# A change to a kernel

A Trainium2 kernel in raw Bass. Each change is traced through the code before it is run; then its result is given, and at the end why.

## The inputs

From the reference program:

~~~python
D_MODEL = 1024
BATCH = 1
SEQ = 512
DEPTH = 2
DEC_BATCH = 8
DEC_SEQ = 1
PAST_LEN = 2048
PAGE_SIZE = 128
N_MIXERS = 2
N_MLA_LAYERS = (DEPTH + 1) // 2
N_POOL_LAYERS = DEPTH // 2
EPS = 1e-6
N_HEADS = 8
QK_NOPE_DIM = 128
QK_ROPE_DIM = 64
V_HEAD_DIM = 128
Q_LORA_RANK = 384
KV_LORA_RANK = 256
CACHE_ROW = KV_LORA_RANK + QK_ROPE_DIM
ROPE_THETA = 10000.0
ATTN_SCALE = (QK_NOPE_DIM + QK_ROPE_DIM) ** -0.5
Q_BLOCK = 128
POOL_WINDOWS = (2, 4, 8, 16)
POOL_GROUPS = len(POOL_WINDOWS)
POOL_GROUP_DIM = D_MODEL // POOL_GROUPS
POOL_STATE_LEN = max(POOL_WINDOWS) - 1
PEER_HEADS = 8
PEER_N_KEYS = 128
PEER_N_EXPERTS = PEER_N_KEYS * PEER_N_KEYS
PEER_TOPK = 16
PEER_QUERY_DIM = 256
PEER_HALF = PEER_QUERY_DIM // 2
PEER_BLOCK = 128
PAGE_POOL_NUM = 5
PAGE_POOL_DEN = 4
kernel_name = 'hybrid_mla_pool_peer_adaln_step'
~~~

The reference program's inputs, by name, type and shape:

~~~text
x_prompt: float32 [1, 512, 1024]
x_sample: float32 [8, 1, 1024]
c_prompt: float32 [1, 1024]
c_sample: float32 [8, 1024]
cache_mla: float32 [1, 160, 128, 320]
state_pool: float32 [1, 8, 15, 1024]
page_table: int32 [8, 16]
norm_mix: float32 [2, 1024]
norm_ffn: float32 [2, 1024]
w_ada: float32 [2, 1024, 6144]
b_ada: float32 [2, 6144]
w_mla_in: float32 [1, 1024, 704]
g_q_lat: float32 [1, 384]
g_kv_lat: float32 [1, 256]
w_uq: float32 [1, 384, 1536]
w_uk: float32 [1, 256, 8, 128]
w_uv: float32 [1, 256, 8, 128]
g_qn_nope: float32 [1, 128]
g_qn_rope: float32 [1, 64]
g_kn_nope: float32 [1, 128]
g_kn_rope: float32 [1, 64]
w_mla_out: float32 [1, 1024, 1024]
w_pool: float32 [1, 4, 256, 256]
pool_scale: float32 [1, 1024]
w_peer_q: float32 [2, 1024, 2048]
peer_subkeys: float32 [2, 8, 2, 128, 128]
peer_u: float32 [2, 16384, 1024]
peer_v: float32 [2, 16384, 1024]
~~~

## The kernel

This version passes the check below. Parts that the changes do not touch are left out, as marked.

~~~python
from contextlib import ExitStack
import numpy as np
import concourse.bass as bass
from concourse import mybir
F32 = mybir.dt.float32
U32 = mybir.dt.uint32
I32 = mybir.dt.int32
ALU = mybir.AluOpType
ACT = mybir.ActivationFunctionType
AX_X = mybir.AxisListType.X
P = 128
D = 1024
# ... lines 13 to 35 left out
TOPK = 16
PEER_HALF = 128
NQ = PH * 2
KK = PH * TOPK
# ... lines 40 to 42 left out
SLOTS = 8
HALF = P // 2
SROWS = PH * NS
WK = DC * 2 * NK + 2 * NK
ADA = 6 * D
def shape_constants():
    inv = (10000.0 ** (-np.arange(0, ROPE, 2) / ROPE)).astype(np.float32)
    pos = np.concatenate([np.arange(SEQ), np.full(NS, PAST)]).astype(np.float32)
    ang = (pos[:, None] * inv[None, :]).astype(np.float32)
    cos, sin = np.cos(ang).astype(np.float32), np.sin(ang).astype(np.float32)
    rot = np.zeros((P, NT + 1, 2, ROPE), np.float32)
    for t in range(NT + 1):
        n = P if t < NT else NS
        rot[:n, t, 0] = np.tile(cos[t * P:t * P + n], 2)
        rot[:n, t, 1] = np.tile(sin[t * P:t * P + n], 2)
    i = np.arange(P)
    small = np.concatenate([
        np.eye(P), np.where(i[None, :] <= i[:, None], 0.0, NEG),
        (i[None, :SROWS] % NS == i[:, None]), (i[:, None] % NS == np.arange(NS)[None, :]),
        np.tile(np.arange(TOPK), (P, 1)), (i[:, None] % HALF == np.arange(HALF)[None, :]),
    ], axis=1).astype(np.float32)
    band = np.zeros((P, 4, 4, P), np.float32)
    for g, w in enumerate(WINDOWS):
        near = (i[:, None] <= i[None, :]) & (i[:, None] > i[None, :] - w)
        band[:, 0, g] = near / np.minimum(i + 1, w)[None, :] - np.eye(P)
        band[:, 1, g] = near / w - np.eye(P)
        band[:, 2, g] = (i[:, None] - P > i[None, :] - w) / w
        r = np.arange(NS * STATE)
        band[:NS * STATE, 3, g, :NS] = ((r[:, None] // STATE == np.arange(NS)) & (r[:, None] % STATE >= STATE - (w - 1))) / w
        band[:NS, 3, g, NS:2 * NS] = np.eye(NS) * (1.0 / w - 1.0)
    return {"rot": rot.reshape(P, -1), "small": small, "band": band.reshape(P, -1)}
def decoder_step(nc, T, O):
    ctx = ExitStack()
    with ctx:
        def sb(name, shape, dt=F32):
            return ctx.enter_context(nc.sbuf_tensor(name, shape, dt))
        sems = {}
        def sem(name):
            if name not in sems:
# ... lines 82 to 88 stand in the diff
        mod_mix = sb("mod_mix", [P, 3, D])
        mod_smp = sb("mod_smp", [P, 3, D])
        hT = sb("hT", [P, DC * P])
        hbuf = sb("hbuf", [P, 3, D])
        work = sb("work", [P, W])
        small = sb("small", [P, 2 * P + SROWS + NS + TOPK + HALF])
        tiny = sb("tiny", [P, 64])
        newton = sb("newton", [P, 48])
        ones = sb("ones", [P, P])
        ident = small[:, 0:P]
        causal = small[:, P:2 * P]
        sel = small[:, 2 * P:2 * P + SROWS]
        selT = small[:, 2 * P + SROWS:2 * P + SROWS + NS]
        iota = small[:, 2 * P + SROWS + NS:2 * P + SROWS + NS + TOPK]
        fold = small[:, 2 * P + SROWS + NS + TOPK:2 * P + SROWS + NS + TOPK + HALF]
        pos = [0]
        def region(base, size, total):
            o = pos[0]
            pos[0] += size
            assert pos[0] <= total, (pos[0], total)
            return base[:, o:o + size]
        w_in = region(big, DC * ZW, 16384).rearrange("p (c n) -> p c n", c=DC)
        w_uq = region(big, QLC * NH * QH, 16384).rearrange("p (c n) -> p c n", c=QLC)
        w_uk_at = pos[0]
        w_uk = region(big, KLC * NH * NOPE, 16384).rearrange("p (c n) -> p c n", c=KLC)
        w_uv = region(big, KLC * NH * VD, 16384).rearrange("p (c n) -> p c n", c=KLC)
        w_ukT_at = pos[0]
        w_ukT = region(big, NH * KL, 16384).rearrange("p (h n) -> p h n", h=NH)
        w_ada = big[:, :].rearrange("p (s c n) -> p s c n", s=4, c=DC)
        w_out = ring[:, :, :]
        pos[0] = 0
        knT = region(work, NH * SEQ, W).rearrange("p (h n) -> p h n", h=NH)
        krT = region(work, SEQ, W)
        rows = region(work, (NT + 1) * ROW, W).rearrange("p (t n) -> p t n", t=NT + 1)
        latT = region(work, KLC * P, W).rearrange("p (c n) -> p c n", c=KLC)
        cqT = region(work, QLC * P, W).rearrange("p (c n) -> p c n", c=QLC)
        pT_odd = region(work, ZW, W)
        qs = region(work, NH * QH, W)
        qnT = region(work, NH * P, W)
        qrT = region(work, NH * P, W)
        pT = [region(work, SEQ, W), pT_odd[:, 0:SEQ]]
        ctxT = [region(work, KLC * P, W), cqT[:, 0:KLC, :].rearrange("p c n -> p (c n)")]
        rot = sb("rot", [P, 2, ROPE])
        spare = mod_smp[:, :, :].rearrange("p m n -> p (m n)")
        gain_all = spare[:, 0:ZW + QH + NOPE]
        sq = spare[:, ZW + QH + NOPE:ZW + QH + NOPE + NH * QH]
        ks = hbuf[:, 1, :]
        z = hbuf[:, 0, 0:ZW]
        oT = hbuf[:, 2, :]
        probs = hT[:, :].rearrange("p (b n) -> p b n", b=2)
        PGRP = 4
        keep = sb("keep", [P, 256])
        own_dram = nc.dram_tensor("own_scores", (NS, NH), F32, kind="Internal").ap()
        cact = hbuf[:, 2, 0:DC * NC].rearrange("p (c n) -> p c n", c=DC)
        ada_stage = work[0:NC, W - D:W].rearrange("p (b n) -> p b n", b=2)
        def ada_bias(l):
            return work[0:NC, 0:ADA] if l == 0 else ring[0:NC, 0:6, :].rearrange("p a n -> p (a n)")
        q_abs = keep[:, 0:128].rearrange("p (c m) -> p c m", c=KLC)
        q_rot = keep[0:ROPE, 128:192]
        s_own = keep[0:1, 192:256]
        pos[0] = 0
        mod_ffn = region(work, 3 * D, W).rearrange("p (m n) -> p m n", m=3)
        h_keep = region(work, D, W)
        gain = h_keep
        diag = region(work, 2 * GRP * HALF, W).rearrange("p (b j n) -> p b j n", b=2, j=GRP)
        chosen = region(work, 2 * 2 * TOPK, W).rearrange("p (a k s) -> p a k s", a=2, k=2)
        work_slot = region(work, 2 * D, W)
        cached_all = region(work, 13 * ROW, W)
        cached_own = region(work, KL, W)
        mod_row = cached_all[:, 0:3 * D].rearrange("p (m n) -> p m n", m=3)
        gain_row = cached_all[:, 3 * D:4 * D]
        cached = [cached_all[:, g * ROW:(g + 1) * ROW] for g in range(13)]
        cached += [mod_smp[:, 2, g * ROW:(g + 1) * ROW] for g in range(3)]
        expert = [region(work, KK, W).bitcast(U32) for _ in range(NT)]
        gate = [region(work, KK, W) for _ in range(NT)]
        expert_s = region(work, TOPK, W).bitcast(U32)
# ... lines 165 to 177 stand in the diff
        pos[0] = 0
        wk = [region(big, WK, 16384) for _ in range(2)]
        band = big[:, 0:16 * P]
        w_pool = big[:, 16 * P:16 * P + DC * GD].rearrange("p (c n) -> p c n", c=DC)
        pos[0] = 2 * WK
        kss = region(big, NPG * NH, 16384)
        krn = region(big, NPG * NH, 16384)
        krt = region(big, NPG * NH, 16384)
        sc_s = region(big, (NPG + 1) * NH, 16384).rearrange("p (g h) -> p g h", g=NPG + 1)
        ps_s = region(big, (NPG + 1) * NH, 16384).rearrange("p (g h) -> p g h", g=NPG + 1)
# ... lines 188 to 193 stand in the diff
        mod_pool = big[:, pos[0]:pos[0] + 3 * D].rearrange("p (m n) -> p m n", m=3)
        gain_pool = big[:, pos[0] + 3 * D:pos[0] + 4 * D]
        hT2_all = region(big, DC * 2 * P, 16384)
        hT2 = hT2_all.rearrange("p (c n) -> p c n", c=DC)
        hTs = hT2_all[:, 0:DC * NS]
        q_diag = hT2_all[:, DC * NS:DC * NS + 2 * PH * SROWS]
        qT = region(big, 4 * P, 16384)
        sco = [region(big, 4 * NK, 16384) for _ in range(2)]
        cand = region(big, 2 * NK, 16384)
        hits = region(big, 2 * NK, 16384)
        cachedT = region(big, 3 * P, 16384)
        assert pos[0] <= w_uk_at
        slot = [big[:, w_uk_at + (i + 1) * 2 * D:w_uk_at + (i + 2) * 2 * D] for i in range(2)] + [work_slot]
        w_uv_late = wk[0][:, 0:KLC * NH * VD].rearrange("p (c n) -> p c n", c=KLC)
        w_out_late = [wk[(i + 1) % 2][:, 0:2 * D].rearrange("p (h n) -> p h n", h=2) for i in range(4)]
        ring_flat = ring[:, :, :].rearrange("p a n -> p (a n)")
        slot += [ring_flat[:, i * 2 * D:(i + 1) * 2 * D] for i in range(4)]
        hid_rep = mod_smp[:, 0:2, :]
        slot += [mod_mix[:, 0:2, :].rearrange("p a n -> p (a n)")]
        hid = [hbuf[:, 0, :], hbuf[:, 1, :], hbuf[:, 2, :], mod_mix[:, 2, :]]
        hid_s, hid_8 = hid[0], hid[1]
        state, pool_gain_s = hid[2], h_keep
        dT = hT
        pb = [ctx.enter_context(nc.psum_tensor(f"bank{i}", [P, 512], F32)) for i in range(8)]
        tokens = lambda t: P if t < NT else NS
        S0, S1 = 2 * NT, 2 * NT + 1
        order = [0, 1, 2, 3, 4, 5, 6, S0, 7, S1]
        TILE_TURNS, SMP_TURNS = KK // GRP, TOPK // GRP
        opens = {}
        at_turn = []
        for i_, n_ in enumerate(order):
            opens[n_] = len(at_turn)
            at_turn += [(i_, n_, k_) for k_ in range(TILE_TURNS if n_ < S0 else SMP_TURNS)]
        TURNS = len(at_turn)
        FIRST = -25
        rows_of = lambda n: P if n < S0 else SROWS
        outs_of = lambda n: P if n < S0 else NS
        layer_of = lambda n: (n // NT) if n < S0 else n - S0
# ... lines 232 to 244 stand in the diff
                ranks[smp_open[n_] + 34 + part_] = (n_, 0, part_)
        def rank_no(n, h):
            return n // 2 * 16 + h * 2 + n % 2 if n < S0 else 64 + n - S0
        norm_turn = {0: -24, 1: -23, 2: 40, 3: 41, 4: opens[2] + 8, 5: opens[2] + 10, 6: opens[4] + 8, 7: opens[4] + 10,
                     S0: smp_open[S0] + 2, S1: smp_open[S1] + 2}
        mix_at = {4: opens[2], 6: opens[4]}
        ybank = lambda i: pb[4:6]
        busy = set(range(41, 46))
        for n_ in range(1, S0):
            busy |= set(range(opens[n_] - 2, opens[n_] + 1))
        for n_ in mix_at:
            busy |= set(range(mix_at[n_] + 3, mix_at[n_] + 14))
        page_turn, tail = {}, {}
        t_ = 2
        for r_ in range(NS):
            for g_ in range(NPG):
                while t_ in busy or t_ + 1 in busy:
                    t_ += 1
                page_turn[t_] = (r_, g_)
                t_ += 2
            tail[r_] = t_
            t_ += 7
        out_turn = max(tail[NS - 1] + 7, head_turn(3, PH - 1) + 1)
        assert out_turn + 10 < smp_open[S0], out_turn
        page_at = {page_turn[k]: k for k in page_turn}
        rank_turn = {ranks[k][0:2]: k for k in ranks if ranks[k][2] == 3}
        def pages_till(t):
            return sum(1 for k in page_turn if k < t)
        def scores_till(t):
            return sum(1 for q in range(NT) for h in range(PH) if head_turn(q, h) - 3 < t)
        def choices_till(t):
            return sum(1 for k in ranks if ranks[k][2] == 3 and ranks[k][0] < S0 and k + 1 < t)
        def hiddens_till(t):
            return sum(1 for n in norm_turn if norm_turn[n] + 1 < t)
        mla_order = [NT] + list(range(NT))
        class Turns:
            def __init__(self, eng, own):
                self.eng, self.own, self.n, self.given = eng, own, {}, {}
            def next(self, name, unit=1, times=1):
# ... lines 284 to 300 left out
        def _(sp):
# ... lines 302 to 404 left out
            def turn(t):
                for q in range(NT):
                    for h in range(PH):
                        i = q * PH + h
                        if h >= 2 and t == head_turn(q, h - 2) - 2:
                            sp.wait_ge(sem("sco_ps"), i - 1)
                            load_head(q // 2, i, h)
                        if q and h < 2 and t == (40, opens[2] + 8, opens[4] + 8)[q - 1] + h:
                            sp.wait_ge(sem("sco_ps"), q * PH)
# ... lines 414 to 438 left out
                for n in mix_at:
                    if t == mix_at[n] - 2:
                        sp.wait_ge(sem("choice_set"), n // 2 * 2 * PH)
# ... lines 442 to 446 left out
                    sp.wait_ge(sem("sco_ps"), NT * PH)
# ... lines 448 to 457 left out
                        sp.wait_ge(sem("sco_ps"), n // 2 * PH)
# ... lines 459 to 494 left out
        def _(pe):
# ... lines 496 to 702 left out
                if n in (5, 7):
                    pe.wait_ge(sem("x_pooled"), n - 4)
                for g in range(4):
                    for a in range(2):
                        c = 2 * g + a
                        last = mm(pb[g // 2][0:m, g % 2 * GD:(g % 2 + 1) * GD], dT[:, c * m:(c + 1) * m], w_pool[:, c, :],
                                  start=(a == 0), stop=(a == 1))
                last.then_inc(sem("map_ps"), 1)
                if n % 2:
                    w.mark(pe.transpose(pb[2][0:1, 0:1], ident[0:1, 0:1], ident[0:1, 0:1]), "mix_w_free")
            def hidden_T(n):
                m = outs_of(n)
                w.next("h_ready")
                if n < S0:
                    if n:
                        pe.wait_ge(sem("hT2_ready"), n)
                    if pages_till(norm_turn[n] + 1):
                        pe.wait_ge(sem("k_squares1"), pages_till(norm_turn[n] + 1))
                    for c in range(DC):
                        last = pe.transpose(pb[2 + c // 4][:, c % 4 * P:(c % 4 + 1) * P], hid[n % 4][:, c * P:(c + 1) * P], ident)
                else:
                    for c in range(DC):
                        last = pe.transpose(pb[2][:, c * NS:(c + 1) * NS], hid_s[0:NS, c * P:(c + 1) * P], ident[0:NS, 0:NS])
                last.then_inc(sem("hT2_ps"), 1)
            def queries(q, h, side):
                i = q * PH + h
                if side == 0:
                    pe.wait_ge(sem(f"wk_in{i % 2}"), 16 * (i // 2 + 1))
                    if h == 0:
                        pe.wait_ge(sem("hT2_ready"), 2 * q + 2)
                    elif i:
                        pe.wait_ge(sem("qT_ready"), i)
                for c in range(DC):
                    last = mm(pb[0][:, side * 2 * P:(side + 1) * 2 * P], wk[i % 2][:, c * 2 * NK + side * NK:c * 2 * NK + (side + 1) * NK],
                              hT2[:, c, :], start=(c == 0), stop=(c == DC - 1), skip_group_check=True)
                if side:
                    last.then_inc(sem("qT_ps"), 1)
            def key_scores(q, h):
                i = q * PH + h
                pe.wait_ge(sem("qT_ready"), i + 1)
                if i:
                    pe.wait_ge(sem("sco_ready"), i)
                if choices_till(head_turn(q, h) - 3):
                    pe.wait_ge(sem("expert_set"), choices_till(head_turn(q, h) - 3))
                for a in range(2):
                    for side in range(2):
                        last = mm(pb[1][:, (2 * a + side) * NK:(2 * a + side + 1) * NK], qT[:, side * 2 * P + a * P:side * 2 * P + (a + 1) * P],
                                  wk[i % 2][:, DC * 2 * NK + side * NK:DC * 2 * NK + (side + 1) * NK], start=True, stop=True, skip_group_check=True)
                last.then_inc(sem("sco_ps"), 1)
            def sample_queries(n, h):
                i = NT * PH + (n - S0) * PH + h
                pe.wait_ge(sem(f"wk_in{i % 2}"), 16 * (i // 2 + 1))
                if h == 0:
                    pe.wait_ge(sem("hT2_ready"), n + 1)
                for side in range(2):
                    for c in range(DC):
                        last = mm(pb[0][:, side * NS:(side + 1) * NS], wk[i % 2][:, c * 2 * NK + side * NK:c * 2 * NK + (side + 1) * NK],
                                  hTs[:, c * NS:(c + 1) * NS], start=(c == 0), stop=(c == DC - 1), skip_group_check=True)
                last.then_inc(sem("smp_q_ps"), 1)
            def sample_scores(n, h):
                i = NT * PH + (n - S0) * PH + h
                pe.wait_ge(sem("smp_q_ready"), (n - S0) * PH + h + 1)
                if h == 0:
                    pe.wait_ge(sem("expert_set"), S0 * PH)
                for side in range(2):
                    last = mm(pb[1 + 2 * side][0:SROWS, 0:NK], q_diag[:, (side * PH + h) * SROWS:(side * PH + h + 1) * SROWS],
                              wk[i % 2][:, DC * 2 * NK + side * NK:DC * 2 * NK + (side + 1) * NK], start=(h == 0), stop=(h == PH - 1))
                last.then_inc(sem("smp_sco_ps"), 1)
            def repeat_hidden(n):
                pe.wait_ge(sem("hT2_ready"), n + 1)
                if n == S1:
                    pe.wait_ge(sem("v_used"), GRP * opens[7])
                for half in range(2):
                    last = mm(pb[2 + half][0:SROWS, :], sel[0:NS, :], hid_s[0:NS, half * 512:(half + 1) * 512], start=True, stop=True)
                last.then_inc(sem("rep_ps"), 1)
            def spread_hidden(n, g):
                if g:
                    pe.wait_ge(sem("spread_ready"), n + 1)
                elif n:
                    pe.wait_ge(sem("k_squares1"), pages_till(opens[n] - 2))
                for half in range(2):
                    for e in range(2):
                        last = mm(pb[2 + half][e * HALF:(e + 1) * HALF, :], ident[:, g * HALF:(g + 1) * HALF],
                                  hid[n % 4][:, half * 512:(half + 1) * 512], start=True, stop=True)
                last.then_inc(sem("spread_ps"), 1)
            def spread_choice(n, h):
                no = rank_no(n, h)
                pe.wait_ge(sem("choice_set"), no + 1)
                if no:
                    pe.wait_ge(sem("expert_set"), no)
                pe.wait_ge(sem("sco_ready"), scores_till(rank_turn[n, h] + 1))
                for g in range(2):
                    for e in range(2):
                        last = mm(pb[1][e * HALF:(e + 1) * HALF, g * TOPK:(g + 1) * TOPK].rearrange("p (k s) -> p k s", k=2),
                                  ident[:, g * HALF:(g + 1) * HALF], chosen[:, n % 2, :, e * 8:(e + 1) * 8], start=True, stop=True)
                last.then_inc(sem("choice_ps"), 1)
            def background(t):
# ... lines 800 to 806 left out
                if t - 1 in ranks and ranks[t - 1][2] == 3 and ranks[t - 1][0] < S0:
                    spread_choice(*ranks[t - 1][0:2])
# ... lines 809 to 840 left out
                for q in range(NT):
                    for h in range(PH):
                        r = head_turn(q, h)
# ... lines 844 to 880 left out
        def _(act):
# ... lines 882 to 885 left out
            w.done(act.activation(hbuf[:, 1, 0:DC * NC], hbuf[:, 0, 0:DC * NC], ACT.Exp, scale=-1.0), "c_exp")
# ... lines 887 to 900 left out
            for i, t in enumerate(mla_order):
# ... lines 902 to 929 left out
                def soften(h):
                    w.next("s_neg")
                    w.done(act.activation(probs[:, h % 2, 0:keys], pb[h % 2][:, 0:keys], ACT.Exp, bias=tiny[:, 56 + h % 2:57 + h % 2],
                                          accum_out=tiny[:, 58 + h % 2:59 + h % 2]), "p_ready")
# ... lines 934 to 950 left out
            def square_page(r, g, half):
                act.wait_ge(sem(f"kk_ps{half}"), r * NPG + g + 1)
                for h in range(4):
                    k = pb[2 + half][:, h * NOPE:(h + 1) * NOPE]
                    at = g * NH + half * 4 + h
                    last = act.activation(k, k, ACT.Square, accum_out=kss[:, at:at + 1])
                last.then_inc(sem(f"k_squares{half}"), 1)
            def exp_scores(r):
                act.wait_ge(sem("s_shift"), r + 1)
                act.activation(ps_s[:, :, :], sc_s[:, :, :], ACT.Exp).then_inc(sem("ps_ready"), 1)
# ... lines 961 to 981 left out
                last.then_inc(sem("spread_ready"), 1)
            def copy_pooled(n):
                w.next("dT_ps")
                if n in (5, 7):
                    act.wait_ge(sem("map_ps"), n - 4)
                if n < S0:
                    for half in range(2):
                        last = act.activation(dT[:, half * 512:(half + 1) * 512], pb[2 + half][:, :], ACT.Copy)
                else:
                    last = act.activation(dT[:, 0:DC * NS], pb[2][:, 0:DC * NS], ACT.Copy)
                last.then_inc(sem("dT_ready"), 1)
            def copy_queries(i):
                act.wait_ge(sem("qT_ps"), i + 1)
                if i:
                    act.wait_ge(sem("sco_ps"), i)
                act.activation(qT, pb[0][:, :], ACT.Copy).then_inc(sem("qT_ready"), 1)
            def copy_scores(q, h):
                i = q * PH + h
                act.wait_ge(sem("sco_ps"), i + 1)
                if i >= 2:
                    act.wait_ge(sem("sides_done"), 2 * (i - 2) + 2)
                act.activation(sco[i % 2], pb[1][:, :], ACT.Copy).then_inc(sem("sco_ready"), 1)
            def copy_sample_queries(n, h):
                act.wait_ge(sem("smp_q_ps"), (n - S0) * PH + h + 1)
                if h == 0:
                    act.wait_ge(sem("q_diag_clear"), 1)
                act.activation(q_diag.rearrange("p (a c) -> p a c", a=2)[:, :, h * (SROWS + NS):h * (SROWS + NS) + NS],
                               pb[0][:, 0:2 * NS].rearrange("p (a c) -> p a c", a=2), ACT.Copy).then_inc(sem("smp_q_ready"), 1)
            def copy_sample_scores(n):
                act.wait_ge(sem("smp_sco_ps"), (n - S0) * PH + PH)
                if n == S0:
                    act.wait_ge(sem("sides_done"), 64)
                for side in range(2):
                    last = act.activation(sco[0][0:SROWS, side * NK:(side + 1) * NK], pb[1 + 2 * side][0:SROWS, 0:NK], ACT.Copy)
                last.then_inc(sem("smp_sco_ready"), 1)
            def copy_repeated(n):
                act.wait_ge(sem("rep_ps"), n - S0 + 1)
                for half in range(2):
                    last = act.activation(hid_8[0:SROWS, half * 512:(half + 1) * 512], pb[2 + half][0:SROWS, :], ACT.Copy)
# ... lines 1021 to 1028 stand in the diff
                    if t == norm_turn[n] + 2:
                        copy_hidden_T(n)
                for n in range(S0):
                    if t == opens[n] - 1:
                        copy_spread(n)
                for n in mix_at:
                    if t == mix_at[n] + 4:
                        copy_pooled(n)
                    if t == mix_at[n] + 6:
                        copy_pooled(n + 1)
                if t == opens[7] + 6:
                    copy_pooled(S1)
                for q in range(NT):
                    for h in range(PH):
                        r = head_turn(q, h)
                        if t == r - 4:
                            copy_queries(q * PH + h)
                        if t == r - 2:
                            copy_scores(q, h)
                for n in (S0, S1):
                    if t == smp_open[n] + 6:
                        copy_repeated(n)
                    for h in range(PH):
                        if t == smp_open[n] + 9 + 3 * h:
# ... lines 1053 to 1059 stand in the diff
            def late_background(t):
                if t + 1 in page_turn:
                    copy_page(*page_turn[t + 1])
                if t - 1 in page_turn:
                    square_page(*page_turn[t - 1], 1)
                if t in page_turn:
                    square_page(*page_turn[t], 0)
                for r in range(NS):
                    if t == tail[r] + 2:
                        exp_scores(r)
            def gelu_turn(t):
                m = rows_of(at_turn[t][1])
                act.wait_ge(sem("dots_set"), (t + 1) * GRP)
                act.activation(acts[0:m, t % 2 * GRP:(t % 2 + 1) * GRP], dots[0:m, t % 2 * GRP:(t % 2 + 1) * GRP], ACT.Gelu)\
                    .then_inc(sem("acts_set"), 1)
            def scale_turn(t):
                n = at_turn[t][1]
                m, o = rows_of(n), outs_of(n)
                scale_rows = fold if n < S0 else selT[0:SROWS, :]
                o = min(o, HALF)
                act.wait_ge(sem("wts_set"), t + 1)
                for j in range(GRP):
                    if t >= 2:
                        act.wait_ge(sem("v_used"), (t - 2) * GRP + j + 1)
                    at = t % 2 * GRP + j
                    act.activation(diag[0:m, t % 2, j, 0:o], scale_rows, ACT.Copy, scale=wts[0:m, at:at + 1]).then_inc(sem("diag_set"), 1)
            for t in range(FIRST, TURNS):
                if t >= 0:
                    gelu_turn(t)
                background(t)
                if t >= 0:
                    scale_turn(t)
                late_background(t)
        @block.gpsimd
        def _(pool):
            nc.gpsimd.memset(ones[:, :], 1.0).then_inc(sem("ones_set"), 1)
            pool.wait_ge(sem("mix_ps"), NT)
            pool.sem_inc(sem("slot_turn"), 1)
            for t in range(TURNS):
                i, n, k = at_turn[t]
                if k % (TOPK // GRP) == 0:
                    if n < S0:
                        pool.wait_ge(sem("expert_set"), rank_no(n, k // (TOPK // GRP)) + 1)
                    else:
                        pool.wait_ge(sem("choice_set"), rank_no(n, 0) + 1)
# ... lines 1105 to 1116 left out
        def _(dve):
            w = Turns(dve, "dve_step")
            d = w.done
            tt, ts, stt = dve.tensor_tensor, dve.tensor_scalar, dve.scalar_tensor_tensor
            w.next("c_exp")
            d(ts(hbuf[:, 1, 0:DC * NC], hbuf[:, 1, 0:DC * NC], 1.0, None, ALU.add))
# ... lines 1123 to 1125 left out
            for i in range(2 * ADA // 512):
# ... lines 1127 to 1130 left out
                bias = ada_bias(l)
                d(tt(ada_stage[:, i % 2, :], pb[i % 2][0:NC, :], bias[:, j * 512:(j + 1) * 512], ALU.add), "ada_row")
            def inverse_root(y, v, t, link):
                link(ts(y.bitcast(I32), v.bitcast(I32), -0.5, float(0x5F3759DF), ALU.mult, ALU.add))
                for _ in range(3):
# ... lines 1136 to 1141 left out
            def norm(xt, hb, m, n):
                d(stt(hb[0:n, :], xt[0:n, :], 1.0, xt[0:n, :], ALU.mult, ALU.mult, accum_out=tiny[0:n, 0:1]))
                d(ts(tiny[0:n, 1:2], tiny[0:n, 0:1], 1.0 / D, EPS, ALU.mult, ALU.add))
# ... lines 1145 to 1163 left out
            for i, t in enumerate(mla_order):
                n = tokens(t)
                if i == 0:
# ... lines 1167 to 1169 left out
                    d(ts(gqr, gqr, SCALE, None, ALU.mult))
                w.next("z_ready")
                for k, (a, b) in enumerate(((0, QL), (QL, QL + KL), (QL + KL, ZW))):
                    d(stt(sq[0:n, a:b], z[0:n, a:b], 1.0, z[0:n, a:b], ALU.mult, ALU.mult, accum_out=tiny[0:n, 4 + k:5 + k]))
                    d(ts(newton[0:n, 24 + k:25 + k], tiny[0:n, 4 + k:5 + k], 1.0 / (b - a), EPS, ALU.mult, ALU.add))
# ... lines 1175 to 1193 left out
                for a, width in ((8, NOPE), (16, ROPE), (24, NOPE)):
                    d(ts(newton[0:n, a + 16:a + 24], tiny[0:n, a:a + 8], 1.0 / width, EPS, ALU.mult, ALU.add))
# ... lines 1196 to 1218 left out
                def row_max(h):
# ... lines 1220 to 1223 left out
                    d(ts(tiny[:, 56 + h % 2:57 + h % 2], tiny[:, 60:61], -1.0, None, ALU.mult), "s_neg")
                row_max(0)
                for h in range(NH):
                    w.next("p_ready")
                    d(dve.reciprocal(tiny[:, 61:62], tiny[:, 58 + h % 2:59 + h % 2]))
                    d(ts(probs[:, h % 2, 0:keys], probs[:, h % 2, 0:keys], tiny[:, 61:62], None, ALU.mult), "p_norm")
# ... lines 1230 to 1247 left out
            def final_scores(r):
# ... lines 1249 to 1252 left out
                e(ts(kss[:, :], kss[:, :], 1.0 / NOPE, EPS, ALU.mult, ALU.add))
                inverse_root(krn[:, :], kss[:, :], krt[:, :], e)
                both = pb[6][:, 0:256].rearrange("p (g a h) -> p g a h", g=NPG, a=2)
                e(tt(sc_s[:, 0:NPG, :], both[:, :, 0, :], krn[:, :].rearrange("p (g h) -> p g h", g=NPG), ALU.mult))
                e(tt(sc_s[:, 0:NPG, :], sc_s[:, 0:NPG, :], both[:, :, 1, :], ALU.add))
                e(ts(sc_s[0:1, NPG, :], s_own[:, r * NH:(r + 1) * NH], 1.0, None, ALU.mult))
                e(dve.tensor_reduce(tiny[:, 8:8 + NH], sc_s[:, :, :].rearrange("p g h -> p h g"), AX_X, ALU.max), "s_max")
                assert at[0] == LINKS
            def top(r):
                dve.wait_ge(sem("max_ps"), r + 1)
                dve.tensor_reduce(tiny[0:NH, 34:35], pb[6][0:NH, 0:P], AX_X, ALU.max).then_inc(sem("smp_tail"), 1)
                dve.wait_ge(sem("smp_tail"), r * 2 + 1)
                ts(tiny[0:NH, 16:24], ident[0:NH, 0:NH], tiny[0:NH, 34:35], None, ALU.mult).then_inc(sem("max_diag"), 1)
            def shift(r):
                dve.wait_ge(sem("maxb_ps"), r + 1)
                tt(sc_s[:, :, :], sc_s[:, :, :], pb[6][:, P:P + NH].unsqueeze(1).to_broadcast([P, NPG + 1, NH]), ALU.subtract)\
                    .then_inc(sem("s_shift"), 1)
            def sums(r):
                dve.wait_ge(sem("ps_ready"), r + 1)
                dve.tensor_reduce(tiny[:, 24:24 + NH], ps_s[:, :, :].rearrange("p g h -> p h g"), AX_X, ALU.add).then_inc(sem("p_sum"), 1)
            def contexts(r):
                dve.wait_ge(sem("ctx_ps"), r + 1)
                dve.reciprocal(tiny[0:NH, 32:33], pb[6][0:NH, 144:145]).then_inc(sem("smp_tail"), 1)
                dve.wait_ge(sem("smp_tail"), r * 2 + 2)
                for c in range(KLC):
                    last = ts(ctx_n[c][0:NH, :], pb[6][0:NH, 160 + c * P:160 + (c + 1) * P], tiny[0:NH, 32:33], None, ALU.mult)
                last.then_inc(sem("ctx_norm"), 1)
            def keep_context(r):
                dve.wait_ge(sem("ctx_cols"), r + 1)
                ts(ctx_s[:, :, :, r:r + 1].rearrange("p c h s -> p c (h s)"), pb[6][:, 432:432 + 2 * NH].rearrange("p (c h) -> p c h", c=KLC),
                   1.0, None, ALU.mult).then_inc(sem("ctx_ready"), 1)
            def add_sample():
                dve.wait_ge(sem("smp_out_ps"), 5)
                w.next("smp_gate_in", 16)
                add_rows(NT, mod_row[:, 2, :], "smp_added", pb[2:4])
            def add_rows(t, gate_, name, banks):
                n = tokens(t)
                for b, bank in enumerate(banks):
                    part = slice(b * 512, (b + 1) * 512)
                    d(tt(bank[0:n, :], bank[0:n, :], gate_[0:n, part], ALU.mult))
                    d(tt(x_tok[0:n, t, part], x_tok[0:n, t, part], bank[0:n, :], ALU.add), name if b else None)
# ... lines 1294 to 1299 stand in the diff
                def need(at, plain=False):
                    dve.wait_ge(sem("rank_step"), at)
                    if plain:
                        dve.sem_inc(sem("link_done"), 1)
                def e(ins):
                    need(step(ins))
                def told(ins, name):
                    ins.then_inc(sem(name), 1)
                    dve.wait_ge(sem(name), no + 1)
                def top_first(src, rest, v8, i8):
                    c = [step(dve.max(v[:, 0:8], s)) for s, v in zip(src, v8)]
                    for s, r, v, i_, c_ in zip(src, rest, v8, i8, c):
                        need(c_, True)
                        dve.max_index(i_[:, 0:8], v[:, 0:8], s)
                        step(dve.match_replace(r, v[:, 0:8], s, LOWEST))
                def top_second(rest, v8, i8):
                    c, k = w.given["rank_step"], len(rest)
                    for j, (r, v) in enumerate(zip(rest, v8)):
                        need(c - k + j + 1, True)
                        step(dve.max(v[:, 8:16], r))
                    for j, (r, v, i_) in enumerate(zip(rest, v8, i8)):
                        need(c + j + 1, True)
                        step(dve.max_index(i_[:, 8:16], v[:, 8:16], r))
                sides = range(2)
                side_src = [scores[0:m, (2 * a + k) * NK:(2 * a + k + 1) * NK] for k in sides]
                side_rest = [cand[0:m, k * NK:(k + 1) * NK] for k in sides]
                side_v = [vals[0:m, k * TOPK:(k + 1) * TOPK] for k in sides]
                side_i = [idx[0:m, k * TOPK:(k + 1) * TOPK] for k in sides]
                if part == 0:
                    if n >= S0:
                        dve.wait_ge(sem("smp_sco_ready"), n - S0 + 1)
                    else:
                        dve.wait_ge(sem("sco_ready"), n // 2 * PH + h + 1)
                    dve.sem_inc(sem("link_done"), 1)
                    top_first(side_src, side_rest, side_v, side_i)
                elif part == 1:
                    top_second(side_rest, side_v, side_i)
                    need(w.given["rank_step"])
                    told(dve.tensor_copy(idxf[0:m, :], idx[0:m, :]), "sides_done")
                elif part == 2:
                    e(tt(cand[0:m, :].rearrange("p (i j) -> p i j", i=TOPK), vals[0:m, 0:TOPK].unsqueeze(2).to_broadcast([m, TOPK, TOPK]),
                         vals[0:m, TOPK:2 * TOPK].unsqueeze(1).to_broadcast([m, TOPK, TOPK]), ALU.add))
                    dve.sem_inc(sem("link_done"), 1)
                    top_first([cand[0:m, :]], [hits[0:m, :]], [best[0:m, :]], [flat[0:m, :]])
                    top_second([hits[0:m, :]], [best[0:m, :]], [flat[0:m, :]])
                    need(w.given["rank_step"])
                    told(ts(soft_n[0:m, 0:1], best[0:m, 0:1], -1.0, None, ALU.mult), "best_ready")
                else:
                    for k, (amount, op) in enumerate(((4, ALU.logical_shift_right), (TOPK - 1, ALU.bitwise_and))):
                        step(ts(place[0:m, k * TOPK:(k + 1) * TOPK].bitcast(U32), flat[0:m, :], amount, None, op))
                    need(w.given["rank_step"])
                    e(dve.tensor_copy(place[0:m, 2 * TOPK:4 * TOPK], place[0:m, 0:2 * TOPK].bitcast(U32)))
                    hot = [s[0:m, :].rearrange("p (m k) -> p m k", m=TOPK) for s in (hits, cand)]
                    first = w.given["rank_step"]
                    for k in sides:
                        step(tt(hot[k], place[0:m, (2 + k) * TOPK:(3 + k) * TOPK].unsqueeze(2).to_broadcast([m, TOPK, TOPK]),
                                iota[0:m, :].unsqueeze(1).to_broadcast([m, TOPK, TOPK]), ALU.is_equal))
                    for k in sides:
                        need(first + 1 + k)
                        step(tt(hot[k], hot[k], idxf[0:m, k * TOPK:(k + 1) * TOPK].unsqueeze(1).to_broadcast([m, TOPK, TOPK]), ALU.mult))
                    for k in sides:
                        need(first + 3 + k)
                        step(dve.tensor_reduce(e_side[0:m, k * TOPK:(k + 1) * TOPK], hot[k], AX_X, ALU.add))
                    need(first + 5)
                    e(ts(e_side[0:m, 0:TOPK], e_side[0:m, 0:TOPK], float(NK), float(l * NK * NK), ALU.mult, ALU.add))
                    e_dst, g_dst = (chosen[:, n % 2, 0, :], chosen[:, n % 2, 1, :]) if n < S0 else (expert_s[0:m, :], gate_s[0:m, :])
                    need(first + 6)
# ... lines 1367 to 1373 stand in the diff
                both = pb[1][:, 0:2 * TOPK].rearrange("p (g k s) -> p k g s", g=2, k=2)
                cols = slice(h * TOPK, (h + 1) * TOPK)
                ts(expert[n % NT][:, cols].rearrange("p (s g) -> p g s", g=2), both[:, 0], 1.0, None, ALU.mult)
                ts(gate[n % NT][:, cols].rearrange("p (s g) -> p g s", g=2), both[:, 1], 1.0, None, ALU.mult).then_inc(sem("expert_set"), 1)
                dve.wait_ge(sem("expert_set"), no + 1)
            def routed(i):
                n = order[i]
                t = tile_of(n)
                dve.wait_ge(sem("y_ps"), i + 1)
                if n == NT:
                    w.next("gate_in", 16)
                add_rows(t, (mod_row if n >= S0 else mod_ffn)[:, 2, :], "x_routed", ybank(i))
            def hidden(n):
                norm(x_tok[0:outs_of(n), tile_of(n), :], hid[n % 4] if n < S0 else hid_s, mod_ffn if n < S0 else mod_row, outs_of(n))
            def mixer_hidden(n):
                s = n >= S0
                hb = hid_s if s else hid[n % 4]
                norm(x_tok[0:outs_of(n), tile_of(n), :], hb, mod_row if s else mod_pool, outs_of(n))
                dve.sem_inc(sem("h_mix"), 1)
            def mixed(n):
                w.next("map_ps")
                add_rows(tile_of(n), (mod_row if n >= S0 else mod_pool)[:, 2, :], "x_pooled", pb[0:2])
            def background(t):
                if t == FIRST:
                    set_mods(mod_ffn, P, gain)
                for n in mix_at:
                    if t == mix_at[n] + 1:
                        set_mods(mod_pool, P, gain_pool)
                    if t == mix_at[n] + 5:
                        w.next("pool_gain_in", 16)
                        d(tt(mod_pool[:, 2, :], mod_pool[:, 2, :], gain_pool, ALU.mult))
                    if t == mix_at[n] + 2:
                        mixer_hidden(n)
                    if t == mix_at[n] + 3:
                        mixer_hidden(n + 1)
                    if t == mix_at[n] + 7:
                        mixed(n)
                    if t == mix_at[n] + 8 and n == 4:
                        d(dve.tensor_copy(h_keep, hid[1]))
# ... lines 1413 to 1449 left out
                if t in ranks:
                    rank(*ranks[t])
                if t - 1 in ranks and ranks[t - 1][2] == 3 and ranks[t - 1][0] < S0:
                    place_choice(*ranks[t - 1][0:2])
            def expert_dots(t):
                n = at_turn[t][1]
                m = rows_of(n)
                if n < S0 and at_turn[t][2] == 0:
                    dve.wait_ge(sem("spread_ps"), 2 * n + 2)
                    for half in range(2):
                        last = ts(hid_rep[:, 1, half * 512:(half + 1) * 512], pb[2 + half][:, :], 1.0, None, ALU.mult)
# ... lines 1461 to 1497 left out
def kernel(**inputs):
# ... lines 1499 to 1518 left out
    return tuple(r.results[0]["out_" + name] for name, _ in _OUTS)
~~~

## The check

Each version is built for the chip and then run in the instruction-level simulator with its race detector on. The run must end, and the outputs must be finite and agree with the reference within bounds. A version can fail by a data race, a semaphore race, a deadlock, NaN or inf, wrong values, a read of memory that it has not written, or a refusal by the build. The simulator fills memory that was never written with NaN and refuses most reads of bytes that still belong to an earlier tile.

## Change 1, to the kernel above

~~~diff
--- before.py
+++ after.py
@@ -82,7 +82,7 @@
                 sems[name] = ctx.enter_context(nc.semaphore(name))
             return sems[name]
         ada_rows = nc.dram_tensor("ada_rows", (DEPTH, NC, ADA), F32, kind="Internal").ap()
-        W = 12228
+        W = 12240
         x_tok = sb("x_tok", [P, NT + 1, D])
         big = sb("big", [P, 16384])
         ring = sb("ring", [P, 8, D])
@@ -165,13 +165,11 @@
         gate_s = region(work, TOPK, W)
         vals = region(work, 2 * TOPK, W)
         idx = region(work, 2 * TOPK, W).bitcast(U32)
-        idxf = region(work, 2 * TOPK, W)
-        best = region(work, TOPK, W)
-        flat = region(work, TOPK, W).bitcast(U32)
+        idxf2 = [region(work, 2 * TOPK, W)]
+        best2 = [region(work, TOPK, W) for _ in range(2)]
+        flat2 = [region(work, TOPK, W).bitcast(U32) for _ in range(2)]
         place = region(work, 4 * TOPK, W)
         e_side = region(work, 2 * TOPK, W)
-        soft = region(work, TOPK, W)
-        soft_n = region(work, 4, W)
         dots = region(work, 2 * GRP, W)
         acts = region(work, 2 * GRP, W)
         wts = region(work, 2 * GRP, W)
@@ -188,6 +186,8 @@
         ctx_s = region(big, KLC * NH * NS, 16384).rearrange("p (c h s) -> p c h s", c=KLC, h=NH)
         oT_s = region(big, NH * NS, 16384)
         pages = region(big, NS * NPG, 16384)[0:1].bitcast(I32)
+        idxf2 += [region(big, 2 * TOPK, 16384)]
+        soft_n2 = [region(big, 4, 16384) for _ in range(2)]
         assert pos[0] <= DC * ZW
         ctx_n = [rot[:, :, :].rearrange("p a b -> p (a b)"), causal]
         pos[0] = DC * ZW
@@ -232,13 +232,13 @@
         tile_of = lambda n: n % NT if n < S0 else NT
         def head_turn(q, h):
             return (8 * h - 12, 54 + 9 * h, opens[2] + 19 + 12 * h, opens[4] + 19 + 12 * h)[q]
-        SIDE_GAP = (4, 4, 7, 7)
+        PART_AT = ((0, 1, 2, 3, 4, 5, 6, 7), (0, 1, 2, 3, 4, 5, 7, 8), (0, 1, 2, 5, 6, 7, 10, 11), (0, 1, 2, 5, 6, 7, 10, 11))
+        PARTS = ((0, 0), (0, 1), (0, 2), (1, 0), (1, 1), (1, 2), (0, 3), (1, 3))
         ranks = {}
         for q_ in range(NT):
             for h_ in range(PH):
-                for a_ in range(2):
-                    for part_ in range(4):
-                        ranks[head_turn(q_, h_) + SIDE_GAP[q_] * a_ + part_] = (2 * q_ + a_, h_, part_)
+                for at_, (a_, part_) in zip(PART_AT[q_], PARTS):
+                    ranks[head_turn(q_, h_) + at_] = (2 * q_ + a_, h_, part_)
         smp_open = {S0: opens[6], S1: opens[7] + 12}
         for n_ in (S0, S1):
             for part_ in range(4):
@@ -1021,8 +1021,9 @@
                 last.then_inc(sem("rep_ready"), 1)
             def soften_best(n, h):
                 m = rows_of(n)
+                best, soft_n = best2[n % 2], soft_n2[n % 2]
                 act.wait_ge(sem("best_ready"), rank_no(n, h) + 1)
-                act.activation(soft[0:m, :], best[0:m, :], ACT.Exp, bias=soft_n[0:m, 0:1], accum_out=soft_n[0:m, 1:2])\
+                act.activation(best[0:m, :], best[0:m, :], ACT.Exp, bias=soft_n[0:m, 0:1], accum_out=soft_n[0:m, 1:2])\
                     .then_inc(sem("soft_ready"), 1)
             def background(t):
                 for n in norm_turn:
@@ -1053,7 +1054,9 @@
                             copy_sample_queries(n, h)
                     if t == smp_open[n] + 32:
                         copy_sample_scores(n)
-                if t in ranks and ranks[t][2] == 2:
+                if t in ranks and ranks[t][2] == 2 and (ranks[t][0] % 2 or ranks[t][0] == S0):
+                    if ranks[t][0] < S0:
+                        soften_best(ranks[t][0] - 1, ranks[t][1])
                     soften_best(ranks[t][0], ranks[t][1])
                 if t == out_turn:
                     copy_sample_heads()
@@ -1294,6 +1297,7 @@
             def rank(n, h, part):
                 l, m, no = layer_of(n), rows_of(n), rank_no(n, h)
                 a = n % 2 if n < S0 else 0
+                idxf, best, flat, soft_n = idxf2[n % 2], best2[n % 2], flat2[n % 2], soft_n2[n % 2]
                 scores = sco[(n // 2 * PH + h) % 2] if n < S0 else sco[0]
                 def step(ins):
                     return w.mark(ins, "rank_step")
@@ -1367,7 +1371,7 @@
                     e(tt(e_dst, e_side[0:m, 0:TOPK], e_side[0:m, TOPK:2 * TOPK], ALU.add))
                     dve.wait_ge(sem("soft_ready"), no + 1)
                     e(dve.reciprocal(soft_n[0:m, 2:3], soft_n[0:m, 1:2]))
-                    told(ts(g_dst, soft[0:m, :], soft_n[0:m, 2:3], None, ALU.mult), "choice_set")
+                    told(ts(g_dst, best[0:m, :], soft_n[0:m, 2:3], None, ALU.mult), "choice_set")
             def place_choice(n, h):
                 no = rank_no(n, h)
                 dve.wait_ge(sem("choice_ps"), no + 1)
~~~

### Trace

1. Hunks in order.
 - W grows from 12228 to 12240.
 - `idxf`, `best`, `flat` become per-parity lists in `work`; `soft` and `soft_n` leave it.
 - `idxf2[1]` and two `soft_n2` go into `big`.
 - `SIDE_GAP` gives way to `PART_AT`/`PARTS`, which moves the keys of `ranks`. Those keys feed `rank_turn`, `choices_till`, the PE `spread_choice`, the DVE `place_choice` and the ACT softening.
 - `soften_best` runs in place over `best`, for two tiles in one turn.
 - `rank` picks buffers by `n % 2`, and part 3 reads `best`.

2. Is `work` large enough? `best` adds 16, `flat` adds 16, `soft` removes 16 and `soft_n` removes 4: net +12, exactly the growth of W.

 SBUF bytes per partition, with NT=4, NS=8, SROWS=64:
 - x_tok 20480, big 65536, ring 32768, mod_mix and mod_smp 24576
 - hT 4096, hbuf 12288, work 48960
 - small 408*4=1632, tiny 256, newton 192, ones 512, rot 512, keep 1024

 The sum is 212832. The Trainium skill's SBUF page gives about 208 KiB usable, 212992 bytes. It fits, on the printed tensors.

3. Does `big` hold the new regions below `DC * ZW` = 8*704 = 5632? WK = 8*256+256 = 2304, so the start is 4608. Three regions of 128 give 4992, two of 136 give 5264, ctx_s 128 gives 5392, oT_s 64 gives 5456, pages 128 gives 5584. `idxf2[1]` ends at 5616 and the two `soft_n2` at 5624. The assert holds. These bytes were `w_in`, last read during the MLA projections, long before the first rank at turn -12; they do not overlap kss, ctx_s or pages.

4. Do the shared scratch buffers survive the new part order? Parts run (0,0),(0,1),(0,2),(1,0),(1,1),(1,2),(0,3),(1,3). Part (1,0) overwrites `vals`, `idx` and `cand`. Part (0,3) needs `flat2[0]`, `idxf2[0]`, `best2[0]`, `soft_n2[0]`, none of which side 1 writes. It uses `hits` and `cand` only as scratch after (1,2) has ended. `place` and `e_side` are written and consumed inside one part 3. DVE links wait through `need`, and `told` waits for completion. The values are right.

5. Does the in-place Exp race? ACT waits `best_ready >= no + 1`, told after the last `best` write and the `soft_n` write; DVE waits `soft_ready >= no + 1` before `reciprocal` and before reading `best`. The next write of `best2[0]` is the next head's part 2, later on DVE. ACT softens n-1 then n, so the counts rise in `rank_no` order. For S0=8 the condition `== S0` holds and for S1=9 the odd test holds; the inner `< S0` prevents a second call. Every part 2 gets one softening.

6. Do the turns collide or stall? Pair 0: r = 8h-12, keys r..r+7, next head at r+8. Pair 1: step 9, last key r+8. Pairs 2 and 3: step 12, last key r+11. Last key of pair 0 is 44+7=51, the first of pair 1 is 54. No key is overwritten. The softening at turn of (1,2) precedes (0,3), so there is no cycle. `sides_done`, `best_ready` and `choice_set` still rise a=0 then a=1.

7. `pb[1]` is shared by `key_scores` (PE writes all four quarters, ACT copies them) and `spread_choice` (PE writes columns 0:32, DVE reads in `place_choice`). Are the computed waits still sufficient? They are `expert_set >= choices_till(head_turn - 3)` with `k + 1 < t`, and `sco_ready >= scores_till(rank_turn + 1)` with `head_turn - 3 < t`. They cover every pair only if no spread turn k+1 equals some head_turn-3.
 - Within pair 0: spreads at r+7 and r+8, next head's value r+5. `scores_till(r+7)` includes it, so the spread waits for the copy. Fine.
 - Within pair 1: spreads r+8, r+9 against r+6. Fine.
 - Pairs 2, 3: spreads r+11, r+12 against r+9. Fine.
 - Between pairs 1 and 2: last spreads at 125 and 126, against opens[2]+16, later. `choices_till` counts both. Fine.

8. Between pairs 0 and 1: head (0,7) has r=44. Part (0,3) is now at 50, so `spread_choice(0, 7)` is at turn 51. Head (1,0) has head_turn 54, and 54-3 = 51. The turns are equal. Before, the parts 3 were at 47 and 51, spreads at 48 and 52, so neither met 51.

 Numbers: `choices_till(51)` counts part-3 keys k with k+1 < 51. Heads 0 to 6 give 14; k=50 gives 51, not counted, and k=51 is not counted. So `key_scores(1,0)` (i=8) waits `qT_ready >= 9`, `sco_ready >= 8`, `expert_set >= 14`. The reader of the spread for n=0, h=7 is `place_choice`, `no` = 14, which raises `expert_set` to 15. The spread itself waits `sco_ready >= scores_till(51)`: heads with head_turn-3 < 51 are eight, so 8, not 9.

9. The line calling `key_scores` is left out. Does its position matter? PE `background` puts `spread_choice` ahead of the q,h loop.
 - If the call is at r-3 = 51, or later, the spread comes first, then the scores matmul with only `expert_set >= 14`. It may overwrite `pb[1]` while DVE has yet to read columns 0:32.
 - If it is earlier, the spread follows with only `sco_ready >= 8`, while ACT's `copy_scores(1,0)` runs at turn 52. The spread overwrites scores being read.

 Each case leaves an unordered pair. DVE at turn 51 first runs `rank(1,7,3)`, then `place_choice(0,7)`, so the read comes late. `qT_ready` 9 comes from ACT at turn 50 and does not depend on it. An unseen wait among PE lines 809 to 840 could happen to order them, but no printed wait does. The skill's PSUM page says a TensorE write and a VectorE access in the same bank and quadrant at once collide, so the lack of order is a PSUM race.

10. Does the next spread fare better? `spread_choice(1,7)` at 52 waits `expert_set >= 15` and `scores_till(52)` = 9. It is ordered itself, but it comes after the scores matmul in queue order and cannot protect the earlier read.

11. Weighing: space, buffer life and semaphore order hold. The one fault is the meeting of turn 51, a PE write to `pb[1]` unordered with the DVE read of the previous choice. The race detector should report it before wrong experts or gates could reach an output. Forecast: a data race.

Verdict before the run: it fails with a data race (chance of passing: 12 in 100).

### Result

The version failed with a data race.

~~~text
PsumBankConflict: PSUM bank conflict (core 0): DVE READ(bank1) and the earlier PE WRITE(bank1) both use PSUM bank 1, partitions 0-31, and nothing orders them: the earlier instruction is PE instruction #1666 and engine DVE is only synchronized with PE instructions through #1657.
Prior Instruction I-4329 :  PE Matmult out=[dt.float32@bank1_set+384:[[512, 128], [1, 128]]] in=[dt.float32@big_set+2176:[[16384, 128], [1, 128]], dt.float32@big_set+8064:[[16384, 128], [1, 128]]] start_tensor_calc=True stop_tensor_calc=True tile_size=(128, 128) tile_position=(0, 0)  update:S[sco_ps]++1
Current Instruction I-24909 : DVE TensorScalarPtr wait:S[choice_ps]>=15 out=[dt.uint32@work_set+10992:[[12240, 128], [1, 2], [2, 8]]] in=[dt.float32@bank1_set:[[512, 128], [16, 2], [1, 8]], 1] op0=AluOpType.mult reverse0=False op1=AluOpType.bypass reverse1=False apply_transpose=False is_tensor_scalar_addr=False is_scalar_tensor_tensor=False is_tensor_tensor_scan=False negate_second_output=False 
~~~

## Trying a fix

Steps 8 and 9 found it. DVE's `choice_ps` >= 15 read is `place_choice(0, 7)`; PE #1666 writes `pb[1]` from `big` column 2176, `key_scores(1, 0)`. DVE's #1657 horizon favours spread-first order, so `choices_till` must count the spread at equal turn, raising 14 to 15.

~~~diff
--- before.py
+++ after.py
@@ -274,5 +274,5 @@
             return sum(1 for q in range(NT) for h in range(PH) if head_turn(q, h) - 3 < t)
         def choices_till(t):
-            return sum(1 for k in ranks if ranks[k][2] == 3 and ranks[k][0] < S0 and k + 1 < t)
+            return sum(1 for k in ranks if ranks[k][2] == 3 and ranks[k][0] < S0 and k + 1 <= t)
         def hiddens_till(t):
             return sum(1 for n in norm_turn if norm_turn[n] + 1 < t)
~~~

`key_scores(1, 0)` then waits `expert_set` >= 15, raised after the DVE read. Other printed counts stay, since only turn 51 meets. The spread at turn 51 still needs only eight score copies, so no printed cycle arises: DVE needs that spread, then PE resumes. The risk is a left-out call order that would make the larger wait a deadlock, or a second fault hidden by the first. The instruction numbers make the deadlock unlikely. Chance of passing: 88 in 100.

The patched version passed the check.

The run confirms that waiting for `expert_set` 15 orders the read before the scores matmul, without deadlock; the patched version was not run on a chip. The patch cures the fault: one wait grows by one, for a read that shares bank 1. It gives up that unsafe overlap and no line of the change. `scores_till` may keep its strict `<`, because the spread comes first in a shared turn.

## Why change 1 failed

In the kernel before the change, part 3 of (0, 7) ran at turn 47, so `k + 1 < t` counted its spread and the same expression already gave 15.

The deciding rule comes from the message and the Trainium skill's PSUM page: two engines on one bank and quadrant must be ordered. A chip could be harmed: a collision error if they overlap, key scores read as expert numbers if the write lands first (not run).

The trace in hindsight. The forecast was right. Step 8 decided it, with the meeting of turns at 51 and the counts 14 and 8; recounted, they hold. Step 9 left the place of the `key_scores` call open; the message settles its first branch, spread first and scores second, and also that no left-out wait ordered the pair. The words "or later" in that branch were wrong: had the call come in that loop at turn 52 or after, `spread_choice(1, 7)` would wait ahead of it for `sco_ready` 9, which only that call leads to, so the run would deadlock. Step 7's closing of the gap between pairs 1 and 2 ("against opens[2]+16, later") rested on `GRP`, whose value is not printed; the patched version, with the same turns, raised nothing there.

To carry over. When a schedule change moves turns from which semaphore counts are computed, recount each strict `<` across the seam between tile pairs as well as inside one; an event that lands on the same turn is not counted, which is safe only if it comes second in that turn or something else, such as another wait, orders the pair.
